# A change to a kernel

A Trainium2 kernel in raw Bass. Each change is traced through the code before it is run; then its result is given, and at the end why.

## The inputs

From the reference program:

~~~python
D_MODEL = 1024
BATCH = 1
SEQ = 256
DEPTH = 2
HEAD_DIM = 64
H_MLA = 8
H_MOBA = 8
MLA_WIDTH = H_MLA * HEAD_DIM
MOBA_WIDTH = H_MOBA * HEAD_DIM
D_MIX = MLA_WIDTH + MOBA_WIDTH
Q_LORA = 256
KV_LORA = 128
NOPE_DIM = 64
ROPE_DIM = 32
V_DIM = HEAD_DIM
QK_DIM = NOPE_DIM + ROPE_DIM
ROPE_THETA = 10000.0
MOBA_BLOCK = 256
MOBA_TOPK = 3
Q_BLOCK = 128
MOBA_Q_CHUNK = 64
N_BUCKETS = 32
REL_MAX_DIST = 4096
EPS = 1e-6
IN_SPLITS = (Q_LORA, KV_LORA, ROPE_DIM, MLA_WIDTH, MOBA_WIDTH, MOBA_WIDTH, MOBA_WIDTH, MOBA_WIDTH)
IN_OFFSETS = (Q_LORA,
              Q_LORA + KV_LORA,
              Q_LORA + KV_LORA + ROPE_DIM,
              Q_LORA + KV_LORA + ROPE_DIM + MLA_WIDTH,
              Q_LORA + KV_LORA + ROPE_DIM + MLA_WIDTH + MOBA_WIDTH,
              Q_LORA + KV_LORA + ROPE_DIM + MLA_WIDTH + 2 * MOBA_WIDTH,
              Q_LORA + KV_LORA + ROPE_DIM + MLA_WIDTH + 3 * MOBA_WIDTH)
GRID_W = 64
BLOCK = 128
NA_HEADS = 8
NA_ROW_K = 8
NA_COL_K = 16
def setup_inputs(seed=0):
    out = dict(first_inputs(seed))
    for name, value in second_inputs(seed + 1).items():
        if name != "x":
            out[name + "_2"] = value
    return out
def setup_inputs(seed=0):
    import zlib
    import numpy as np
    out = dict(_drawn_inputs(seed))
    spreads = {}
    factors = {'norm_g': 4.2,
     'b_ada': 2.977,
     'mla_q_norm_g': 8.0,
     'mla_kv_norm_g': 3.878,
     'mla_q_g': 8.0,
     'mla_k_g': 8.0,
     'moba_q_g': 8.0,
     'moba_k_g': 8.0,
     'sw_sink_2': 21.624,
     'ffn2_post_g_2': 9.765,
     'ffn1_pre_g_2': 6.285,
     'ffn1_post_g_2': 8.0,
     'mix_pre_g_2': 2.815,
     'diff_lambda_k1_2': 7.085,
     'diff_subln_g_2': 4.478,
     'b_gate_2': 5.745,
     'mix_post_g_2': 4.425}
    for name, (base, spread) in spreads.items():
        noise = np.random.default_rng([zlib.crc32(name.encode()), seed]).standard_normal(out[name].shape)
        drawn = base * np.exp(spread * noise) if base else spread * noise
        out[name] = __import__('jax').numpy.asarray(drawn.astype(out[name].dtype))
    for name, factor in factors.items():
        out[name] = (out[name] * factor).astype(out[name].dtype)
    return out
~~~

## The kernel

This version passes the check below. Parts that the changes do not touch are left out, as marked.

~~~python
from contextlib import ExitStack
import numpy as np
import concourse.bass as bass
from concourse import mybir
F = mybir.dt.float32
R = mybir.dt.float32r
I32 = mybir.dt.int32
ALU = mybir.AluOpType
ACT = mybir.ActivationFunctionType
AX = mybir.AxisListType.X
DM = 1024
NL = 2
# ... lines 13 to 16 left out
NW = 5
AHEAD = 3
C_ID, C_CAUS, C_SW, C_NA, C_COS, C_SIN, C_INV, C_ZERO, C_ONE, C_OH = (
    0, 128, 384, 768, 832, 960, 1088, 1104, 1360, 1488)
C_END = C_OH + 512
# ... lines 22 to 49 left out
class Op:
    def __init__(self, eng, fn, after, sem):
        self.eng, self.fn, self.after, self.sem = eng, fn, after, sem
        self.val, self.mark = 0, sem is not None
class Queues:
    def __init__(self):
        self.q = {n: [] for n in ("pe", "act", "dve", "pool", "sp")}
    def put(self, eng, fn, after, sem=None):
        op = Op(eng, fn, [a for a in after if a is not None], sem)
# ... lines 59 to 62 left out
    def number(self, sems):
        for eng, ops in self.q.items():
            n = 0
            for op in ops:
                if op.sem is None and op.mark:
# ... lines 68 to 70 left out
    def replay(self, eng, e):
        seen = {}
        for op in self.q[eng]:
            for a in op.after:
                sem = a.sem if a.sem is not None else self.sems[a.eng]
# ... lines 76 to 79 left out
            if op.sem is not None:
# ... lines 81 to 85 left out
        self.ap, self.free = ap, []
# ... lines 87 to 89 left out
    def get(self):
        self.n += 1
        return self.items[(self.n - 1) % len(self.items)]
# ... lines 93 to 95 left out
        self.ready = {}
        self.last = []
def program(nc, d, out):
    ctx = ExitStack()
    with ctx:
# ... lines 101 to 104 left out
        banks = [Bank(ctx.enter_context(nc.psum_tensor(f"pb{i}", [128, 512], F))[:, :]) for i in range(8)]
# ... lines 106 to 119 left out
        scratch = nc.dram_tensor("bias_scratch", (8, 512), F, kind="Internal").ap()
# ... lines 121 to 146 left out
def build(nc, d, out, q, plan, recording, banks, raw, wh, wl, xt_h, xt_l, h, cst, rows, cols, bc, st,
          s_raw, s_aux, scratch, sb, ov):
    tag = "r" if recording else ""
    def tile(where, name, shape, dt=F):
        return sb(name + tag, shape, dt, where)
    def mm(o, a, b, start, stop, after=()):
        return q.put("pe", lambda e: e.matmul(o, a, b, start=start, stop=stop), after)
    ident = cst[:, C_ID:C_ID + 128]
    def tr(o, a, after=()):
        n = a.shape[0]
        return q.put("pe", lambda e: e.transpose(o, a, ident[0:n, 0:n]), after)
    def act(o, a, func=ACT.Copy, after=(), **kw):
        return q.put("act", lambda e: e.activation(o, a, func, **kw), after)
    def ts(o, a, s1, s2, op0, op1, after=()):
        if op1 is None:
            return q.put("dve", lambda e: e.tensor_scalar(o, a, s1, None, op0), after)
        return q.put("dve", lambda e: e.tensor_scalar(o, a, s1, s2, op0, op1), after)
    def stt(o, a, s, b, op0, op1, after=()):
        return q.put("dve", lambda e: e.scalar_tensor_tensor(out=o, in0=a, scalar=s, in1=b, op0=op0, op1=op1), after)
    def tt(o, a, b, op, after=(), eng="dve"):
        return q.put(eng, lambda e: e.tensor_tensor(o, a, b, op), after)
    def ttr(o, a, b, scale, init, op0, op1, acc, after=()):
        return q.put("dve", lambda e: e.tensor_tensor_reduce(
            out=o, in0=a, in1=b, scale=scale, scalar=init, op0=op0, op1=op1, accum_out=acc), after)
    def copy(o, a, after=(), eng="dve"):
        return q.put(eng, lambda e: e.tensor_copy(o, a), after)
    def recip(o, a, after=()):
        return q.put("dve", lambda e: e.reciprocal(o, a), after)
    def red(o, a, op, after=()):
        return q.put("dve", lambda e: e.tensor_reduce(o, a, AX, op), after)
    counts = {}
    def dma(eng, o, a, name, after=()):
        s = s_aux[name]
        op = q.put(eng, lambda e: e.dma_start(o, a), after, s)
        counts[name] = counts.get(name, 0) + 16
        op.val = counts[name]
        return op
# ... lines 184 to 203 left out
    def issue_splits(upto):
        while state["split"] <= min(upto, len(plan) - 1):
# ... lines 206 to 213 left out
            free = last_use.get(w - NW)
# ... lines 215 to 246 left out
    rot = Ring(banks[4:7])
# ... lines 248 to 250 left out
    def fill():
        pace["credit"] += pace["rate"]
        while pace["credit"] >= 1 and filler:
            pace["credit"] -= 1
            filler.pop(0)()
        if not filler:
            pace["credit"] = 0.0
    def over(chunks):
        pace["rate"], pace["credit"] = len(filler) / chunks, 0.0
# ... lines 260 to 266 stand in the diff
        last = [None, None]
        for c0 in range(0, nk, per):
            kk = min(per, nk - c0)
            c, hi, lo, hop, lop = take(wv[:, c0:c0 + kk, n0:n0 + n], kk, n)
            if hi is None or lo is None:
                lo = hi
            for t in range(2):
                o = pair[t].ap[:, 0:n]
                for k in range(kk):
                    first, final = c0 + k == 0, c0 + k == nk - 1
                    kx = k0 + c0 + k
                    xh = x.hi[:, kx, t * 128:t * 128 + 128]
                    xl = x.lo[:, kx, t * 128:t * 128 + 128]
                    need = list(x.ready[kx]) + [hop, lop] + (pair[t].free if first else [])
                    mm(o, xh, hi[:, k, :], first, False, need)
# ... lines 282 to 289 stand in the diff
    def to_xt(src, nch, x, c0, after, scale=1.0, cscale=None, affine=None, tmp=None):
        for c in range(0, nch, 2):
            m = min(2, nch - c)
            b = rot.get()
            for j in range(m):
                for t in range(2):
                    o = b.ap[:, j * 256 + t * 128:j * 256 + t * 128 + 128]
                    p = tr(o, src(c + j, t), after=after(c + j, t) + b.free)
            if affine is not None:
                reads = []
                for j in range(m):
                    a, s = affine(c + j)
                    v = tmp.get()
                    m1 = ts(v, b.ap[:, j * 256:j * 256 + 256], a, s, ALU.mult, ALU.add, after=[p])
                    hop = act(x.hi[:, c0 + c + j, :], v, after=[m1] + x.last)
                    lop = tt(x.lo[:, c0 + c + j, :], v, x.hi[:, c0 + c + j, :].bitcast(F), ALU.subtract,
                             after=[hop] + x.last)
                    x.ready[c0 + c + j] = (hop, lop)
                    reads = [m1]
                b.free = reads
            elif cscale is not None:
                for j in range(m):
                    hop = act(x.hi[:, c0 + c + j, :], b.ap[:, j * 256:j * 256 + 256], scale=cscale(c + j),
                              after=[p] + x.last)
                for j in range(m):
                    lop = stt(x.lo[:, c0 + c + j, :], b.ap[:, j * 256:j * 256 + 256], cscale(c + j),
                              x.hi[:, c0 + c + j, :].bitcast(F), ALU.mult, ALU.subtract, after=[hop] + x.last)
                    x.ready[c0 + c + j] = (hop, lop)
                b.free = [lop]
            else:
                v = b.ap[:, 0:m * 256].rearrange("p (c n) -> p c n", n=256)
                hi, lo = x.hi[:, c0 + c:c0 + c + m, :], x.lo[:, c0 + c:c0 + c + m, :]
                hop = act(hi, v, scale=scale, after=[p] + x.last)
                lop = stt(lo, v, scale, hi.bitcast(F), ALU.mult, ALU.subtract, after=[hop] + x.last)
                for j in range(m):
                    x.ready[c0 + c + j] = (hop, lop)
                b.free = [lop]
    stat_no = [0]
    def stat(n):
        a = stat_no[0]
        if a % 768 + n > 768:
            a = (a // 768 + 1) * 768
        stat_no[0] = a + n
        return st[:, a % 768:a % 768 + n]
    halves = cols[:, 126:127]
    def rstd(ss, n, width, after):
        v = stat(n)
        a = ts(v, ss, 1.0 / width, EPS, ALU.mult, ALU.add, after=after)
        r = stat(n)
        return r, tt(r, v, halves.to_broadcast([128, n]) if n > 1 else halves, ALU.pow, after=[a, zc], eng="pool")
# ... lines 340 to 353 left out
    ld_x = dma("act", h[:, :, :], d["x"].rearrange("b (t p) n -> p (b t) n", p=128), "x")
    bc_of = {}
    at = 0
    for name, w in (("mla_q_g", 96), ("mla_k_g", 96), ("moba_q_g", 64), ("moba_k_g", 64),
# ... lines 358 to 361 left out
        ld_bc = dma("pool", bc[:, at:at + NL * w],
                    bass.AP(tensor=a.tensor, offset=0, ap=[[0, 128], [1, NL * w]]), "bc")
        at += NL * w
    def bvec(name, l):
        a, w = bc_of[name]
        return bc[:, a + l * w:a + l * w + w]
# ... lines 368 to 373 left out
    b.free = [mk_ccol]
    b1 = ExitStack()
    ov.enter_context(b1)
    th = Ring([tile(b1, f"th{i}", [128, 512]) for i in range(2)])
    th_free = {}
    z0 = tile(b1, "z0", [128, 2, 416])
    mq = tile(b1, "mq", [128, 2, 768])
    mkv = tile(b1, "mkv", [128, 2, 1024])
    mk = tile(b1, "mk", [128, 2, 768])
    qkv = tile(b1, "qkv", [128, 2, 1536])
    sg = tile(b1, "sg", [128, 2, DM])
# ... lines 385 to 390 left out
    mod = tile(b1, "mod", [128, 2, 32])
# ... lines 392 to 399 left out
    xn = ob
# ... lines 401 to 409 left out
    def ada(l, j0, j1, pair_, steps):
        wv = d["w_ada"][l].rearrange("(c p) n -> p c n", p=128)
        row_bank, col_bank = pair_
        def one(j, kq):
            c, hi, lo, hop, lop = take(wv[:, 2 * kq:2 * kq + 2, j * 512:j * 512 + 512], 2, 512)
            lo = hi if lo is None else lo
            for k in range(2):
                kx = 2 * kq + k
                mm(row_bank.ap[:, :], cst8[:, kx, 0:128], hi[:, k, :], kx == 0, False,
                   after=[hop, mk_c] + row_bank.free)
                p = mm(row_bank.ap[:, :], cst8[:, kx, 1:129], lo[:, k, :], False, kx == 7, after=[lop])
# ... lines 421 to 423 left out
            v = th.get()
            a = act(v[0:2, :], row_bank.ap[0:2, :], after=[p] + th_free.get(id(v), []))
            row_bank.free = [a]
            ada.turn.append((j, v, a))
            th_free[id(v)] = [a]
        def turn_row():
            j, v, a = ada.turn.pop(0)
            for f in range(4):
                p = mm(col_bank.ap[:, j * 4 + f:j * 4 + f + 1], v[0:2, f * 128:f * 128 + 128],
                       cst[0:2, C_ONE:C_ONE + 1], True, True, after=[a, ld_cst] + col_bank.free)
            th_free[id(v)] = [p]
            ada.last = p
        for j in range(j0, j1):
            for kq in range(4):
                steps.append(lambda j=j, kq=kq: one(j, kq))
                if kq == 0 and j > j0:
                    steps.append(turn_row)
        steps.append(turn_row)
    ada.turn = []
    def ada_cols(l, j0, j1, pair_):
        bcol = cols[:, row_of["b_ada"] + l * 24 + j0 * 4:row_of["b_ada"] + l * 24 + j1 * 4]
        a = tt(mod[:, l, j0 * 4:j1 * 4], pair_[1].ap[:, j0 * 4:j1 * 4], bcol, ALU.add, after=[ada.last, mk_cols])
        pair_[1].free = [a]
        return a
    gpair = gem.get()
    start_steps = []
# ... lines 450 to 455 stand in the diff
    posf = stat(2)
    a = copy(posf, posi[:, :], after=[ld_pos])
    A0, A1, A2, A3 = (ang[:, i, :] for i in range(4))
    angi = ang[:, 4, :].bitcast(I32)
    TWO_PI = 2.0 * np.pi
    P1 = float(np.float32(6.28125))
    P2 = float(np.float32(TWO_PI - 6.28125))
    P3 = float(np.float32(TWO_PI - 6.28125 - np.float64(np.float32(TWO_PI - 6.28125))))
    for t in range(2):
        a = ts(A0[:, t * 16:t * 16 + 16], cst[:, C_INV:C_INV + 16], posf[:, t:t + 1], None, ALU.mult, None,
# ... lines 466 to 468 left out
    for which in range(2):
        shift = 0.25 if which == 0 else 0.0
        a = ts(A1, A0, 1.0 / TWO_PI, shift, ALU.mult, ALU.add, after=prev)
        a = copy(angi, A1, after=[a])
        a = copy(A1, angi, after=[a])
        a = stt(A2, A1, -P1, A0, ALU.mult, ALU.add, after=[a])
        a = stt(A3, A1, -P2, A2, ALU.mult, ALU.add, after=[a])
        a = stt(A2, A1, -P3, A3, ALU.mult, ALU.add, after=[a])
        a = ts(A3, A2, 2.0 * shift * np.pi, float(np.float32(3.1415925)), ALU.add, ALU.min, after=[a])
        a = ts(ang[:, 5 + which, :], A3, float(np.float32(-3.1415925)), None, ALU.max, None, after=[a])
        prev = [a]
        turns.append(a)
    for at, which, sign in ((0, 0, 1.0), (16, 0, 1.0), (32, 1, -1.0), (48, 1, 1.0)):
        v = ang[:, 5 + which, :].rearrange("p (t f) -> p t f", t=2)
        mk_rope = act(rope[:, :, at:at + 16], v, ACT.Sin, after=[turns[which]], scale=sign)
    cg, gp = tile(b1, "cg", [128, 8]), tile(b1, "gp", [128, 4])
    one_cg = q.put("pool", lambda e: e.memset(cg[:, :], 1.0), ())
    for l in L:
        for j, nm in enumerate(("moba_q_g", "moba_k_g", "mla_q_g", "mla_k_g")):
            a = d[nm]
            for r in range(2 if j < 2 else 1):
                ld_cg = dma("pool", cg[64 * r:64 * r + 64, 4 * l + j:4 * l + j + 1],
                            bass.AP(tensor=a.tensor, offset=l * a.shape[1], ap=[[1, 64], [1, 1]]), "cg", after=[one_cg])
    mk_gp = tt(gp[:, :], cg[:, 0:8:2], cg[:, 1:8:2], ALU.mult, after=[ld_cg])
    b = rot.get()
# ... lines 494 to 519 stand in the diff
            b = rot.get()
            pb = pbuf.get()
            outs = []
            pr = units[t][i]
# ... lines 524 to 529 stand in the diff
                s = pb[:, j * 256:j * 256 + nk]
# ... lines 531 to 545 stand in the diff
            pb, outs = hold[k]
            b = rot.get()
            pt = ptbuf.get()
            if "combine" in pr[0]:
                srcs = [(pb[:, 0:256], 256)]
            else:
                srcs = [(pb[:, j * 256:j * 256 + 256], pr[j]["nk"]) for j in range(2)]
            for j, (s, nk) in enumerate(srcs):
                for c in range(nk // 128):
                    p = tr(b.ap[:, j * 256 + c * 128:j * 256 + c * 128 + 128], s[:, c * 128:c * 128 + 128],
                           after=outs + b.free)
            pfree[id(pb)] = [p]
            nk, m = srcs[0][1], len(srcs)
            o = pt[:, :].rearrange("p (j n) -> p j n", n=256)[:, 0:m, 0:nk]
            i_ = b.ap[:, :].rearrange("p (j n) -> p j n", n=256)[:, 0:m, 0:nk]
            a = turn_evac(o, i_, [p] + ptfree.get(id(pt), []))
            b.free = [a]
            hold[k] = (pt, a, m, nk)
        def values(k):
            t, i = line[k]
            pt, a, m, nk = hold[k]
            for j in range(m):
                u = units[t][i][j]
                o = obank.ap[:, u["o"] * u["dv"]:u["o"] * u["dv"] + u["dv"]]
                for c in range(nk // 128):
                    p = mm(o, pt[:, j * 256 + c * 128:j * 256 + c * 128 + 128], u["v"](c), c == 0,
                           c == nk // 128 - 1, after=[a] + u["vready"] + obank.free)
            ptfree[id(pt)] = [p]
            if i == len(units[t]) - 1:
# ... lines 575 to 580 stand in the diff
        def step(k):
            if 1 <= k <= n:
                join(k - 1)
            if 2 <= k <= n + 1:
                turn(k - 2)
            if k < n:
                scores(k)
# ... lines 588 to 592 left out
        return act(o, i, after=after)
    def by_dve(o, i, after):
        return copy(o, i, after=after)
# ... lines 596 to 599 left out
    def squares(src, nh, hd, after):
        v = th.get()
        w = v[:, 0:nh * hd]
        a = act(w, src, ACT.Square, after=after + th_free.get(id(v), []))
        ss = stat(nh)
        r = red(ss, w.rearrange("p (h d) -> p h d", d=hd), ALU.add, after=[a])
        th_free[id(v)] = [r]
        return ss, r
    def bh(v, nh, hd):
# ... lines 609 to 626 stand in the diff
        ready = {}
        def evac_to(dst, key, scale=None):
            def f(t, ps, op):
                kw = {} if scale is None else {"scale": scale[t]}
                a = act(dst(t), ps, after=[op], **kw)
                ready[key, t] = a
                return [a]
            return f
        gemm(x, 0, 8, w_in, 0, 416, evac_to(lambda t: z0[:, t, :], "z"))
        crd = []
        for t in range(2):
            (s1, a1), (s2, a2) = squares(z0[:, t, 0:256], 1, 256, [ready["z", t]]), squares(
# ... lines 639 to 648 stand in the diff
        def moba_norm(nm, off, t):
            s = qkv[:, t, off:off + 512]
# ... lines 651 to 657 stand in the diff
            a1 = tt(r3[:, :, 0:16], v[:, :, 16:32], bg(rope[:, t, 32:48], nh), ALU.mult,
                    after=after + [mk_rope] + th_free.get(id(w), []))
            a2 = tt(r3[:, :, 16:32], v[:, :, 0:16], bg(rope[:, t, 48:64], nh), ALU.mult, after=after)
            a3 = tt(v, v, bg(rope[:, t, 0:32], nh), ALU.mult, after=[a1, a2])
            a4 = tt(v, v, r3, ALU.add, after=[a3])
            th_free[id(w)] = [a4]
            return a4
# ... lines 665 to 681 stand in the diff
            v = th.get()
            kn = kvv[:, :, 0:64]
            a = act(v[:, :].rearrange("p (h d) -> p h d", d=64), kn, ACT.Square,
                    after=[ready["kv0", t], ready["kv1", t]] + th_free.get(id(v), []))
            a = red(ssk, v[:, :].rearrange("p (h d) -> p h d", d=64), ALU.add, after=[a])
            th_free[id(v)] = [a]
            ssr = stat(1)
            kr = z0[:, t, 384:416]
            a_r = act(krg[:, t, 32:64], kr, ACT.Square, after=[ready["z", t]], accum_out=ssr)
            sst = stat(8)
            a = ts(sst, ssk, ssr, None, ALU.add, None, after=[a, a_r])
# ... lines 693 to 700 stand in the diff
            got = None
            for j in range(0, nblk, 2):
                m = min(2, nblk - j)
                b = rot.get()
                for i in range(m):
                    for t in range(2):
                        p = tr(b.ap[0:width, i * 256 + t * 128:i * 256 + t * 128 + 128], src(j + i, t),
                               after=after(t) + b.free)
                got = act(dst[0:width, j:j + m, :],
                          b.ap[0:width, 0:m * 256].rearrange("p (c n) -> p c n", n=256), after=[p] + war, scale=scale)
                b.free = [got]
            return got
        o_ready = {}
        def head_out(off, key):
            def f(t, ps, sums, last, outs):
                rec = stat(8)
                a = recip(rec, sums, after=outs)
                o3 = ob[:, t, off:off + 512].rearrange("p (h d) -> p h d", d=64)
                o = tt(o3, ps.rearrange("p (h d) -> p h d", d=64), bh(rec, 8, 64), ALU.mult, after=[a, last])
                o_ready[key, t] = o
                return [o]
            return f
        def evac_silu(off):
            def f(t, ps, op):
                v = th.get()
                a = act(v[:, :], ps, ACT.Tanh, after=[op] + th_free.get(id(v), []), scale=0.5)
                o = stt(sg[:, t, off:off + 512], v[:, :], 1.0, ps, ALU.add, ALU.mult, after=[a])
                th_free[id(v)] = [o]
                ready["g", off, t] = o
                return [o]
            return f
# ... lines 732 to 742 stand in the diff
            mk_mbias = tt(mbias[:, :, :], gv[:, :, ::-1], caus.unsqueeze(1).to_broadcast([128, 8, 256]), ALU.add,
                          after=[ld_gv, ld_cst])
        kq = turn_heads(lambda j, t: qkv[:, t, j * 128:j * 128 + 128], 4, qt, 128, lambda t: [nb["qb", t]], [])
        kk_ = turn_heads(lambda j, t: qkv[:, t, 512 + j * 128:512 + j * 128 + 128], 4, kt, 128,
                         lambda t: [nb["kb", t]], [mk_gp], scale=gp[:, 2 * l:2 * l + 1])
        vr = [ready["vb", 0], ready["vb", 1]]
        def moba_unit(hh, t):
            rows_ = slice(64 * (hh % 2), 64 * (hh % 2) + 64)
            nk = 128 * (t + 1)
            return {"q": qt[rows_, hh // 2, t * 128:t * 128 + 128], "k": kt[rows_, hh // 2, 0:nk], "nk": nk,
                    "bias": mbias[:, hh, 128 - 128 * t:256], "nscale": -0.125, "ready": [kq, kk_],
                    "bready": [mk_mbias], "dv": 64, "o": hh, "si": hh, "vready": vr,
                    "v": lambda k: qkv[:, k, 1024 + hh * 64:1024 + hh * 64 + 64]}
        filler += attention(pair(moba_unit, same_rows), head_out(512, "moba"), pbuf, ptbuf, by_act)
        over(8)
        gemm(xc, 0, 2, d["mla_w_uq"][l], 0, 512, evac_to(lambda t: mq[:, t, 0:512], "q0"))
        gemm(xc, 0, 2, d["mla_w_uq"][l], 512, 256, evac_to(lambda t: mq[:, t, 512:768], "q1"))
# ... lines 760 to 766 stand in the diff
            if filler:
                mixed.append(filler.pop(0))
        filler.extend(mixed)
        over(4)
        gemm(x, 0, 8, w_in, 416, 512, evac_silu(0))
        drain()
        moba_done = o_ready["moba", 1]
        kq2 = turn_heads(lambda j, t: mq[:, t, j * 96:j * 96 + 96], 8, qt, 96, lambda t: nm_["q", t], [moba_done])
        kk2 = turn_heads(lambda j, t: mk[:, t, j * 96:j * 96 + 96], 8, kt, 96, lambda t: nm_["k", t], [moba_done, mk_gp],
                         scale=gp[0:96, 2 * l + 1:2 * l + 2])
        kvr = [ready["kv0", 0], ready["kv1", 0], ready["kv0", 1], ready["kv1", 1]]
        def mla_unit(hh, t):
            nk = 128 * (t + 1)
            sc, sc_ops = qsc[t]
            return {"q": qt[0:96, hh, t * 128:t * 128 + 128], "k": kt[0:96, hh, 0:nk], "nk": nk,
                    "bias": caus[:, 128 - 128 * t:256], "nscale": sc[:, hh:hh + 1], "ready": [kq2, kk2],
# ... lines 783 to 786 left out
        gemm(x, 0, 8, w_in, 2464, 512, evac_silu(512))
        if l == 0:
# ... lines 789 to 791 left out
            more.append(lambda: mods.append(ada_cols(0, 4, 6, gpair)))
            ada(1, 0, 6, gpair, more)
            more.append(lambda: mods.append(ada_cols(1, 0, 6, gpair)))
            mods = []
            for s in more:
                s()
                fill()
# ... lines 799 to 818 left out
        def evac_out(n0, l=l):
            def f(t, ps, op):
                v = th.get()
                a = tt(v[:, :], ps, gate[:, n0:n0 + 512], ALU.mult, after=[op, g_cp] + th_free.get(id(v), []))
                o = tt(h[:, t, n0:n0 + 512], h[:, t, n0:n0 + 512], v[:, :], ALU.add, after=[a])
                th_free[id(v)] = [o]
                h_new[t, n0] = o
                return [a]
            return f
        for n0 in (0, 512):
            gemm(x, 0, 8, d["w_out"][l], n0, 512, evac_out(n0))
        h_ready = [[h_new[t, 0], h_new[t, 512]] for t in range(2)]
# ... lines 831 to 833 left out
    th = Ring([tile(b2, f"ti{i}", [128, 512]) for i in range(3)])
# ... lines 835 to 840 left out
    def bcast(name, l, n0, n, phase=None):
# ... lines 842 to 847 left out
    def pre_norm(g_name, l, hr):
        to_xt(lambda c, t: h[:, t, c * 128:c * 128 + 128], 8, x, 0, lambda c, t: hr[t],
              cscale=lambda c: col(g_name, 8 * l + c))
        rs = []
        for t in range(2):
            ss = stat(2)
# ... lines 854 to 859 left out
            sm = stat(1)
# ... lines 861 to 864 left out
        for t in range(2):
            r, ro = rs[t]
            a = ts(keep[:, t:t + 1], r, 1.0, None, ALU.mult, None, after=[ro])
            a1 = ts(keep[:, 2 + t:3 + t], r, 0.5, None, ALU.mult, None, after=[ro])
# ... lines 869 to 872 left out
    def post_norm(yg, g_name, l, factor, hr):
        i, g, g_op = bcast(g_name, l, 0, DM)
        ss = stat(4)
        got, part = {}, {}
        def evac(n0):
            def f(t, ps, op):
                v = th.get()
                k = 2 * t + n0 // 512
                a = act(v[:, :], ps, ACT.Square, after=[op] + th_free.get(id(v), []), accum_out=ss[:, k:k + 1])
                th_free[id(v)] = [a]
                o = tt(yg[:, t, n0:n0 + 512], ps, g[:, n0:n0 + 512], ALU.mult, after=[op, a, g_op])
                got[t, n0] = (a, o)
                if n0 == 0:
                    m = stat(1)
                    part[t] = (m, ts(m, ss[:, k:k + 1], 1.0 / (DM * factor * factor), EPS / (factor * factor),
                                     ALU.mult, ALU.add, after=[a]))
                ring_free[i] = [o]
                return [o]
            return f
        def finish():
            rs = []
# ... lines 894 to 907 left out
    def ffn(l, hr, pre, w_gu, w_down, post):
        keep, kr = pre_norm(pre, l, hr)
        fx = ExitStack()
        big = XT(tile(fx, f"big_h{l}{pre}", [128, 22, 256], R), tile(fx, f"big_l{l}{pre}", [128, 22, 256], R))
        big.last = list(settled)
# ... lines 913 to 918 left out
        for j in range(6):
# ... lines 920 to 922 left out
            def ev_gate(t, ps, op, sgv=sgv, s_ok=s_ok, n=n):
                v = th.get()
                a = act(v[:, 0:n], ps, ACT.Tanh, after=[op] + kr[t] + th_free.get(id(v), []),
                        scale=keep[:, 2 + t:3 + t])
# ... lines 927 to 943 left out
        evac, finish = post_norm(yg, post, l, 0.5, hr)
        filler.append(pend.pop(0))
        for n0 in (0, 512):
# ... lines 947 to 950 left out
    def mixer(l, hr):
        keep, kr = pre_norm("mix_pre_g_2", l, hr)
# ... lines 953 to 961 left out
        xb = XT(tile(mx, f"xb_h{l}", [128, 4, 256], R), tile(mx, f"xb_l{l}", [128, 4, 256], R))
        xb.last = list(settled)
        pbufs = Ring([tile(mx, f"p2_{i}{l}", [128, 512]) for i in range(3)])
        pts = Ring([tile(mx, f"pt2_{i}{l}", [128, 512]) for i in range(2)])
        w_in = d["w_in_2"][l]
        ready = {}
# ... lines 968 to 974 left out
            def f(t, ps, op):
                for o, i in zip(dst(t), src(ps)):
                    a = act(o, i, after=[op] + kr[t] + ev.war, scale=keep[:, t:t + 1])
                ready[key, t] = a
                return [a]
            return f
        ev.war = list(settled)
        def turn2(src, nblk, dst, after, war):
            got = None
            for j in range(0, nblk, 2):
# ... lines 985 to 990 left out
                got = act(dst[:, j:j + m, :], b.ap[:, 0:m * 256].rearrange("p (c n) -> p c n", n=256),
# ... lines 992 to 995 left out
        def head_out(key):
            def f(t, ps, sums, last, outs):
                rec = stat(8)
                a = recip(rec, sums, after=outs)
                o = tt(O[:, t, :].rearrange("p (h d) -> p h d", d=64), ps.rearrange("p (h d) -> p h d", d=64),
                       bh(rec, 8, 64), ALU.mult, after=[a, last] + xb_turned + settled)
                o_ready[key, t] = [o]
                return [o]
            return f
        xb_turned = []
        for i, nm in enumerate(("qa", "ka", "va")):
            gemm(x, 0, 8, w_in, i * 512, 512, ev(lambda t, i=i: [A[:, t, i * 512:i * 512 + 512]], nm))
        mask = cst[:, C_NA:C_NA + 64].unsqueeze(1).to_broadcast([128, 48, 64])
        mk_nab = stt(nab[:, :, :], G[:, :, ::-1], 8.0, mask, ALU.mult, ALU.add, after=[g_ld[-1]] + settled)
        ra = turn2(lambda j, t: A[:, t, j * 128:j * 128 + 128], 4, qts[0], lambda t: [ready["qa", t]], settled)
        rb_ = turn2(lambda j, t: A[:, t, 512 + j * 128:512 + j * 128 + 128], 4, kts[0],
                    lambda t: [ready["ka", t]], settled)
        nabh = nab[:, :, :].rearrange("p (h u) w -> p h (u w)", u=6)
        def na_unit(hh, t):
            rw = slice(64 * (hh % 2), 64 * (hh % 2) + 64)
            return {"q": qts[0][rw, hh // 2, t * 128:t * 128 + 128], "k": kts[0][rw, hh // 2, :], "nk": 256,
                    "bias": nabh[:, hh, (2 - 2 * t) * 64:(2 - 2 * t) * 64 + 256], "nscale": -0.125,
                    "ready": [ra, rb_], "bready": [mk_nab], "dv": 64, "o": hh, "si": hh, "vready": [ready["va", 0], ready["va", 1]],
# ... lines 1019 to 1021 left out
        def rope2(v, nh, t, after):
            cosb = bg(cst[:, C_COS + t * 64:C_COS + t * 64 + 64], nh)
            sinb = cst[:, C_SIN + t * 64:C_SIN + t * 64 + 64]
            w = th.get()
            r3 = w[:, 0:nh * 64].rearrange("p (h d) -> p h d", d=64)
            a1 = tt(r3[:, :, 0:32], v[:, :, 32:64], bg(sinb[:, 0:32], nh), ALU.mult,
                    after=after + th_free.get(id(w), []))
            a2 = tt(r3[:, :, 32:64], v[:, :, 0:32], bg(sinb[:, 32:64], nh), ALU.mult, after=after)
            a3 = tt(v, v, cosb, ALU.mult, after=[a1, a2])
            a4 = tt(v, v, r3, ALU.add, after=[a3])
            th_free[id(w)] = [a4]
# ... lines 1033 to 1038 stand in the diff
                def ev_gate(t, ps, op):
                    v = th.get()
                    a = stt(v[:, :], ps, keep[:, t:t + 1], bgt, ALU.mult, ALU.add,
                            after=[op, b_op] + kr[t] + th_free.get(id(v), []))
                    w = sgt.get()
                    a2 = act(w[:, :], v[:, :], ACT.Tanh, after=[a] + sgt_free.get(id(w), []), scale=0.5)
                    th_free[id(v)] = [a2]
# ... lines 1046 to 1048 left out
                def ev_y(t, ps, op):
                    w, a2 = tg[t]
                    m = merged[:, t, n0:n0 + 512]
                    if n == 0:
                        o = stt(m, w[:, :], 1.0, ps, ALU.add, ALU.mult, after=[op, a2, mk_nab])
                        sgt_free[id(w)] = [o]
                        out_[t, n0] = o
                        return [o]
                    a = stt(w[:, :], w[:, :], 1.0, ps, ALU.add, ALU.mult, after=[op, a2])
                    o = tt(m, m, w[:, :], ALU.add, after=[a, m_ready[t, n0]])
# ... lines 1059 to 1067 stand in the diff
        sgt = Ring([tile(mx, f"mg{i}{l}", [128, 512]) for i in range(3)])
        sgt_free = {}
        gemm(x, 0, 8, w_in, 1536, 512, ev(
            lambda t: [B[:, t, 0:512].rearrange("p (j g d) -> p g j d", j=4, g=2)], "qb",
            lambda ps: [ps.rearrange("p (g j d) -> p g j d", g=2, j=4)]))
        gemm(x, 0, 8, w_in, 2048, 256, ev(lambda t: [B[:, t, 512:768]], "kvb"))
        drain()
# ... lines 1075 to 1077 left out
        def sw_rope(t):
            rq[t] = [rope2(B[:, t, 0:512].rearrange("p (h d) -> p h d", d=64), 8, t, [ready["qb", t]]),
                     rope2(B[:, t, 512:640].rearrange("p (h d) -> p h d", d=64), 2, t, [ready["kvb", t]])]
        def sw_turn():
            sw_ready.append(turn2(lambda j, t: B[:, t, j * 128:j * 128 + 128], 4, qts[1], lambda t: rq[t], settled))
            sw_ready.append(turn2(lambda j, t: B[:, t, 512:640], 1, kts[1], lambda t: rq[t], settled))
        def sw_unit(hh, t):
            g = hh // 4
            rw = slice(64 * g, 64 * g + 64)
            return {"q": qts[1][rw, hh % 4, t * 128:t * 128 + 128], "k": kts[1][rw, 0, :], "nk": 256,
                    "bias": cst[:, C_SW + 128 - 128 * t:C_SW + 384 - 128 * t], "nscale": -0.125, "ready": sw_ready,
                    "bready": [ld_cst, mk_sink], "dv": 64, "o": hh, "si": hh,
                    "vready": [ready["kvb", 0], ready["kvb", 1]], "sink": sinks[:, hh:hh + 1],
# ... lines 1091 to 1097 left out
        ro = {}
        def c_rope(nm, off, t):
            ro[nm, t] = [rope2(A[:, t, off:off + 512].rearrange("p (h d) -> p h d", d=64), 8, t, [ready[nm, t]])]
        for i, nm in enumerate(("qc", "kc")):
# ... lines 1102 to 1114 left out
        def combine(pb, outs, sums):
# ... lines 1116 to 1118 left out
            a1 = tt(f, rc[:, 1:2], neg_lam, ALU.mult, after=[a, mk_lam])
            a2 = ts(pb[:, 256:512], pb[:, 256:512], f, None, ALU.mult, None, after=[a1])
            a3 = stt(pb[:, 0:256], pb[:, 0:256], rc[:, 0:1], pb[:, 256:512], ALU.mult, ALU.add, after=[a2, a])
# ... lines 1122 to 1130 left out
        def diff_out(t, ps, sums, last, outs):
            v = th.get()
            a = act(v[:, :], ps, ACT.Square, after=[last] + th_free.get(id(v), []))
            ss = stat(4)
# ... lines 1135 to 1153 left out
        evac, finish = post_norm(yg, "mix_post_g_2", l, 1.0, hr)
        for n0 in (0, 512):
# ... lines 1156 to 1160 left out
        def f(t, ps, sums, last, outs):
            rec = stat(8)
            a = recip(rec, sums, after=outs)
            o = tt(B[:, t, 0:512].rearrange("p (h d) -> p h d", d=64), ps.rearrange("p (h d) -> p h d", d=64),
                   bh(rec, 8, 64), ALU.mult, after=[a, last])
            o_ready["b", t] = [o]
            return [o]
# ... lines 1168 to 1172 left out
    for l in L:
        stat_sink[l] = sk[:, l * 8:l * 8 + 8]
        es = []
# ... lines 1176 to 1183 left out
        ex = stat(2)
# ... lines 1185 to 1189 left out
    for l in L:
        h_ready, settled = ffn(l, h_ready, "ffn1_pre_g_2", "ffn1_w_gu_2", "ffn1_w_down_2", "ffn1_post_g_2")
        h_ready, settled = mixer(l, h_ready)
        h_ready, settled = ffn(l, h_ready, "ffn2_pre_g_2", "ffn2_w_gu_2", "ffn2_w_down_2", "ffn2_post_g_2")
# ... lines 1194 to 1220 left out
~~~

## The check

Each version is built for the chip and then run in the instruction-level simulator with its race detector on. The run must end, and the outputs must be finite and agree with the reference within bounds. A version can fail by a data race, a semaphore race, a deadlock, NaN or inf, wrong values, a read of memory that it has not written, or a refusal by the build. The simulator fills memory that was never written with NaN and refuses most reads of bytes that still belong to an earlier tile.

## Change 1, to the kernel above

~~~diff
--- before.py
+++ after.py
@@ -260,7 +260,7 @@
     def drain():
         while filler:
             filler.pop(0)()
-    def gemm(x, k0, nk, w, n0, n, evac, filling=True):
+    def gemm(x, k0, nk, w, n0, n, evac, mid=None):
         wv = w.rearrange("(c p) n -> p c n", p=128)
         pair = gem.get()
         per = 1024 // n
@@ -282,8 +282,9 @@
                     mm(o, xh, lo[:, k, :], False, False)
                     last[t] = mm(o, xl, hi[:, k, :], False, final)
             done(c, last[1])
-            if filling:
-                fill()
+            if mid is not None and c0 == per:
+                mid()
+            fill()
         x.last = [last[1]]
         for t in range(2):
             pair[t].free = evac(t, pair[t].ap[:, 0:n], last[t])
@@ -450,6 +451,9 @@
     ada(0, 0, 4, gpair, start_steps)
     for s in start_steps[:6]:
         s()
+    relb = tile(b1, "relb", [32, 8])
+    ld_rel = dma("pool", relb[:, :], d["rel_bias"], "g")
+    ld_oh = dma("act", mq[0:32, 0, 0:512], d["consts"][0:32, C_OH:C_END], "oh")
     for t in range(2):
         ld_pos = dma("pool", posi[:, t:t + 1], bass.AP(tensor=d["positions"].tensor, offset=128 * t, ap=[[1, 128], [1, 1]]),
                      "pos")
@@ -494,26 +498,26 @@
     p = tr(b.ap[:, 0:126], rows[0:126, :], after=[ld_id, ld_c, ld_rows] + b.free)
     mk_cols = copy(cols[:, 8:126], b.ap[:, 8:126], after=[p])
     b.free = [mk_cols]
-    for s in start_steps[6:]:
+    h_ready = [[ld_x], [ld_x]]
+    def rows_norm():
+        rs = []
+        for t in range(2):
+            ss = stat(1)
+            a = act(xn[:, t, :], h[:, t, :], ACT.Square, after=h_ready[t] + x.last, accum_out=ss)
+            rs.append(rstd(ss, 1, DM, [a]))
+        return [ts(xn[:, t, :], h[:, t, :], r, None, ALU.mult, None, after=[ro]) for t, (r, ro) in enumerate(rs)]
+    for s in start_steps[6:12]:
+        s()
+    xready = rows_norm()
+    for s in start_steps[12:]:
         s()
     a_mod = ada_cols(0, 0, 4, gpair)
-    b = rot.get()
-    relb = tile(b1, "relb", [32, 8])
-    ld_oh = dma("act", mq[0:32, 0, 0:512], d["consts"][0:32, C_OH:C_END], "oh")
-    ld_rel = dma("pool", relb[:, :], d["rel_bias"], "g")
-    p = mm(b.ap[0:8, :], relb[:, :], mq[0:32, 0, 0:512], True, True, after=[ld_rel, ld_oh] + b.free)
-    rb = mk[0:8, 0, 0:512]
-    a = act(rb, b.ap[0:8, :], scale=8.0, after=[p])
-    b.free = [a]
-    a = dma("pool", scratch, rb, "scr", after=[a])
-    ld_scr = a
-    gv = sg[:, :, :].rearrange("p t (h u) -> p (t h) u", u=256)
     caus = cst[:, C_CAUS:C_CAUS + 256]
     def attention(units, o_dst, pbuf, ptbuf, turn_evac):
         line = [(t, i) for t in range(2) for i in range(len(units[t]))]
         n = len(line)
         sums = [stat(8), stat(8)]
-        hold = {}
+        hold, sinks_of = {}, {}
         done_exp = [[], []]
         def scores(k):
             t, i = line[k]
@@ -524,6 +528,7 @@
             for j, u in enumerate(pr):
                 last = mm(b.ap[:, j * 256:j * 256 + u["nk"]], u["q"], u["k"], True, True, after=u["ready"] + b.free)
             b.free = []
+            tops, late = [], []
             for j, u in enumerate(pr):
                 nk = u["nk"]
                 m = stat(1)
@@ -531,15 +536,18 @@
                 r = ttr(s, b.ap[:, j * 256:j * 256 + nk], u["bias"], u["nscale"], u.get("sink", 3e38),
                         ALU.add, ALU.min, m, after=[last] + u["bready"] + pfree.get(id(pb), []))
                 b.free.append(r)
+                tops.append((s, m, r))
+            for u, (s, m, r) in zip(pr, tops):
                 sm = sums[t][:, u["si"]:u["si"] + 1]
                 ex = act(s, s, ACT.Exp, after=[r], scale=-1.0, bias=m, accum_out=sm)
                 if "sink" in u:
                     es = stat(1)
                     e1 = act(es, u["sink"], ACT.Exp, after=[r], scale=-1.0, bias=m)
-                    done_exp[t].append(tt(sm, sm, es, ALU.add, after=[ex, e1]))
+                    late.append((sm, es, [ex, e1]))
                 outs.append(ex)
             done_exp[t] += outs
             hold[k] = (pb, outs)
+            sinks_of[k] = late
         def turn(k):
             t, i = line[k]
             pr = units[t][i]
@@ -575,6 +583,8 @@
                 obank.free = o_dst(t, obank.ap, sums[t], p, done_exp[t])
         def join(k):
             t, i = line[k]
+            for sm, es, ops in sinks_of[k]:
+                done_exp[t].append(tt(sm, sm, es, ALU.add, after=ops))
             if "combine" in units[t][i][0]:
                 pb, outs = hold[k]
                 hold[k] = (pb, units[t][i][0]["combine"](pb, outs, sums[t][:, 2 * i:2 * i + 2]))
@@ -609,18 +619,13 @@
         return v.unsqueeze(2).to_broadcast([128, nh, hd])
     def bg(v, nh):
         return v.unsqueeze(1).to_broadcast([128, nh, v.shape[1]])
-    h_ready = [[ld_x], [ld_x]]
     xtmp = Ring([dg[:, 0:256], dg[:, 256:512]])
     for l in L:
         ac = tile(b1, f"ac{l}", [128, 8])
         g8 = cols[:, row_of["norm_g"] + l * 8:row_of["norm_g"] + l * 8 + 8]
         mk_a = stt(ac[:, :], mod[:, l, 8:16], 1.0, g8, ALU.add, ALU.mult, after=[a_mod, mk_cols])
-        xready = []
-        for t in range(2):
-            ss = stat(1)
-            a = act(xn[:, t, :], h[:, t, :], ACT.Square, after=h_ready[t] + x.last, accum_out=ss)
-            r, ro = rstd(ss, 1, DM, [a])
-            xready.append(ts(xn[:, t, :], h[:, t, :], r, None, ALU.mult, None, after=[ro]))
+        if l:
+            xready = rows_norm()
         to_xt(lambda c, t: xn[:, t, c * 128:c * 128 + 128], 8, x, 0, lambda c, t: [xready[t]],
               affine=lambda c, ac=ac, l=l: (ac[:, c:c + 1], mod[:, l, c:c + 1]), tmp=xtmp)
         w_in = d["w_in"][l]
@@ -639,10 +644,19 @@
                 z0[:, t, 256:384], 1, 128, [ready["z", t]])
             r1, o1 = rstd(s1, 1, 256, [a1])
             r2, o2 = rstd(s2, 1, 128, [a2])
+            crd.append((r1, o1, r2, o2))
+        for t, (r1, o1, r2, o2) in enumerate(crd):
             n1 = ts(z0[:, t, 0:256], z0[:, t, 0:256], r1, None, ALU.mult, None, after=[o1])
             n2 = ts(z0[:, t, 256:384], z0[:, t, 256:384], r2, None, ALU.mult, None, after=[o2])
-            crd.append([n1, n2])
+            crd[t] = [n1, n2]
         if l == 0:
+            b = rot.get()
+            p = mm(b.ap[0:8, :], relb[:, :], mq[0:32, 0, 0:512], True, True, after=[ld_rel, ld_oh] + b.free)
+            rb = mk[0:8, 0, 0:512]
+            a = act(rb, b.ap[0:8, :], scale=8.0, after=[p])
+            b.free = [a]
+            ld_scr = dma("pool", scratch, rb, "scr", after=[a])
+            gv = sg[:, :, :].rearrange("p t (h u) -> p (t h) u", u=256)
             ld_gv = dma("pool", gv, bass.AP(tensor=scratch.tensor, offset=0, ap=[[1, 128], [512, 8], [1, 256]]), "gv",
                         after=[ld_scr])
         nb = {}
@@ -651,7 +665,7 @@
             ss, a = squares(s, 8, 64, [ready[nm, t]])
             r, ro = rstd(ss, 8, 64, [a])
             s3 = s.rearrange("p (h d) -> p h d", d=64)
-            nb[nm, t] = tt(s3, s3, bh(r, 8, 64), ALU.mult, after=[ro])
+            return lambda: nb.update({(nm, t): tt(s3, s3, bh(r, 8, 64), ALU.mult, after=[ro])})
         def rope1(v, nh, t, after):
             w = th.get()
             r3 = w[:, 0:nh * 32].rearrange("p (h d) -> p h d", d=32)
@@ -665,17 +679,19 @@
         nm_ = {}
         qsc = {}
         def mla_q(t):
+            got = [ready["q0", t], ready["q1", t]]
+            ss = stat(8)
+            for z in range(2):
+                v = th.get()
+                a = act(v[:, 0:384], mq[:, t, 384 * z:384 * z + 384], ACT.Square, after=got + th_free.get(id(v), []))
+                a = red(ss[:, 4 * z:4 * z + 4], v[:, 0:384].rearrange("p (h d) -> p h d", d=96), ALU.add, after=[a])
+                th_free[id(v)] = [a]
+            r, ro = rstd(ss, 8, 96, [a])
+            qr = mq[:, t, :].rearrange("p (h d) -> p h d", d=96)[:, :, 64:96]
+            a = tt(qr, qr, bg(bvec("mla_q_g", l)[:, 64:96], 8), ALU.mult, after=got + [ld_bc])
+            nm_["q", t] = [rope1(qr, 8, t, [a])]
             sc = stat(8)
-            got = [ready["q0", t], ready["q1", t]]
-            os_ = []
-            for z in range(2):
-                s1, a1 = squares(mq[:, t, 384 * z:384 * z + 384], 4, 96, got)
-                r1, o1 = rstd(s1, 4, 96, [a1])
-                os_.append(ts(sc[:, 4 * z:4 * z + 4], r1, -(96 ** -0.5), None, ALU.mult, None, after=[o1]))
-            qsc[t] = (sc, os_)
-            qr = mq[:, t, :].rearrange("p (h d) -> p h d", d=96)[:, :, 64:96]
-            a = tt(qr, qr, bg(bvec("mla_q_g", l)[:, 64:96], 8), ALU.mult, after=got + os_ + [ld_bc])
-            nm_["q", t] = [rope1(qr, 8, t, [a])]
+            qsc[t] = (sc, [ts(sc, r, -(96 ** -0.5), None, ALU.mult, None, after=[ro])])
         def mla_k(t):
             kvv = mkv[:, t, :].rearrange("p (h d) -> p h d", d=128)
             ssk = stat(8)
@@ -693,8 +709,11 @@
             r, ro = rstd(sst, 8, 96, [a])
             a2 = tt(krg[:, t, 0:32], kr, bvec("mla_k_g", l)[:, 64:96], ALU.mult, after=[ld_bc, ready["z", t]])
             a3 = rope1(krg[:, t, 0:32].unsqueeze(1), 1, t, [a2])
+            nm_["kr", t] = (kn, r, ro, a3)
+        def mla_k2(t):
+            kn, r, ro, a3 = nm_["kr", t]
             kv = mk[:, t, :].rearrange("p (h d) -> p h d", d=96)
-            a = tt(kv[:, :, 0:64], kn, bh(r, 8, 64), ALU.mult, after=[ro])
+            a = tt(kv[:, :, 0:64], kn, bh(r, 8, 64), ALU.mult, after=[ro, mk_mbias])
             b_ = tt(kv[:, :, 64:96], bg(krg[:, t, 0:32], 8), bh(r, 8, 32), ALU.mult, after=[a3, ro])
             nm_["k", t] = [a, b_]
         def turn_heads(src, nblk, dst, width, after, war, scale=1.0):
@@ -732,11 +751,11 @@
         gemm(x, 0, 8, w_in, 928, 512, evac_to(lambda t: qkv[:, t, 0:512], "qb"))
         to_xt(lambda c, t: z0[:, t, c * 128:c * 128 + 128], 3, xc, 0, lambda c, t: crd[t],
               cscale=lambda c, l=l: col("mla_q_norm_g", 2 * l + c) if c < 2 else col("mla_kv_norm_g", l))
-        moba_norm("qb", 0, 0)
-        moba_norm("qb", 0, 1)
+        for f in [moba_norm("qb", 0, t) for t in range(2)]:
+            f()
         gemm(x, 0, 8, w_in, 1440, 512, evac_to(lambda t: qkv[:, t, 512:1024], "kb"))
-        moba_norm("kb", 512, 0)
-        moba_norm("kb", 512, 1)
+        for f in [moba_norm("kb", 512, t) for t in range(2)]:
+            f()
         gemm(x, 0, 8, w_in, 1952, 512, evac_to(lambda t: qkv[:, t, 1024:1536], "vb"))
         drain()
         if l == 0:
@@ -760,7 +779,8 @@
         gemm(xc, 2, 1, d["mla_w_ukv"][l], 0, 512, evac_to(lambda t: mkv[:, t, 0:512], "kv0"))
         gemm(xc, 2, 1, d["mla_w_ukv"][l], 512, 512, evac_to(lambda t: mkv[:, t, 512:1024], "kv1"))
         mixed = []
-        prep = [lambda: mla_q(0), lambda: mla_q(1), lambda: mla_k(0), lambda: mla_k(1)]
+        prep = [lambda: mla_q(0), lambda: mla_q(1), lambda: mla_k(0), lambda: mla_k(1), lambda: mla_k2(0),
+                lambda: mla_k2(1)]
         while filler or prep:
             if prep:
                 mixed.append(prep.pop(0))
@@ -1033,6 +1053,8 @@
             return a4
         def branch(n, o_src, oready):
             out_ = {}
+            def turn_o():
+                to_xt(lambda c, t: o_src[:, t, c * 128:c * 128 + 128], 4, xb, 0, lambda c, t: oready[t])
             for n0 in (0, 512):
                 i, bgt, b_op = bcast("b_gate_2", l, n * DM + n0, 512)
                 tg = {}
@@ -1059,9 +1081,7 @@
                     sgt_free[id(w)] = [o]
                     out_[t, n0] = o
                     return [a]
-                gemm(x, 0, 8, w_in, 3840 + n * DM + n0, 512, ev_gate)
-                if n0 == 0:
-                    to_xt(lambda c, t: o_src[:, t, c * 128:c * 128 + 128], 4, xb, 0, lambda c, t: oready[t])
+                gemm(x, 0, 8, w_in, 3840 + n * DM + n0, 512, ev_gate, mid=turn_o if n0 == 0 else None)
                 gemm(xb, 0, 4, d["w_branch_2"][l, n], n0, 512, ev_y)
             m_ready.update(out_)
         m_ready = {}
~~~

### Trace

1. Hunks in order.
- `gemm` loses `filling`, gains `mid`, called at `c0 == per`; `fill()` becomes unconditional.
- `relb`, `ld_rel` (sem "g") and `ld_oh` (sem "oh", into `mq[0:32, 0, 0:512]`) move to just after the first six start steps.
- `rows_norm` (writes `xn`, reads `h`) runs after start step 12. The bias matmul block leaves this place.
- Attention: all `ttr` first, then the exps. The sink add moves to `join` through `sinks_of`.
- Layer loop: `rows_norm()` only for l=1. `crd` is built in two loops. The bias matmul, `rb` and the `scratch` DMA now follow the z0 gemm.
- `moba_norm` returns a closure. `mla_q` uses one `rstd` for eight heads and drops `os_` from the rope wait. `mla_k` splits, and `mla_k2` adds `mk_mbias`.
- `branch`: `turn_o` runs inside the gate gemm.

2. `mid` arithmetic. The gate gemm has n=512, so `per = 1024 // n` = 2 and nk=8: c0 = 0, 2, 4, 6. `c0 == per` holds exactly once, at c0=2, so `to_xt` is emitted once, before `gemm(xb, ...)` reads `x.ready[kx]`. The open accumulation sits in `pair[t]`, a `gem` bank pair. The transposes go to `rot = Ring(banks[4:7])`. Whether `gem` holds only banks 0 to 3 is in an unprinted line, but ordinary attention fillers already put rot-bank matmuls between chunks, so the separation does not rest on `mid`. The first matmul of a group clears written-bits only in its own bank.

3. Can `turn_o` collide with a filler inside `rot`? `scores` and `turn` each take a bank, and before returning leave `b.free` as the readers (`b.free.append(r)`, `b.free = [a]`). `to_xt` leaves `b.free = [lop]`. No bank is half used when `mid()` runs. For the writes to `xb`, `hop` and `lop` carry `x.last`, which the previous branch's last `gemm(xb, ...)` set. The n0=512 gemm passes `mid=None`, so `xb` keeps its contents for the second `gemm(xb, ...)`.

4. Is `oready[t]` present one `fill()` after the branch begins, where it used to have four? The calls to `branch` are left out. A printed `drain()` stands after the "kvb" gemm and finishes the first attention. The calls for branches 1 and 2 cannot be checked from print. This stays a small residue. A hidden caller with `filling=` would likewise fail; none is printed.

5. `ld_oh` early: who touches `mq` between the DMA and the matmul? Printed writers are `evac_to(lambda t: mq[...], "q0")` and "q1", and `mla_q`, all later. Afterwards `act(rb, ..., after=[p])` makes the ACT queue wait for the matmul, and the q0 evacuation is an ACT op behind that wait, so the overwrite is ordered. Whether `ang` aliases `mq` is unprinted. The matmul waits `[ld_rel, ld_oh] + b.free`. K=32 and M=8, fp32 operands, start partition 0: legal.

6. Semaphore "g": `ld_rel` has its cumulative value from `dma`. Between the new issue place and the new wait, the printed DMAs use "pos", "cg" and "oh". No printed "g" DMA falls between, so no other increment can meet the wait.

7. `rb = mk[0:8, 0, 0:512]` is written by ACT, read by `ld_scr`, then `ld_gv` waits `ld_scr`. Who overwrites `mk`? Only `mla_k2`, after `mk_mbias`, which waits `ld_gv`. `mk_mbias` is assigned after the "vb" gemm and its drain, before `prep` exists; at l=1 the name still holds the layer-0 op. `gv` lies in `sg`, whose next writer is the DVE `stt` of `evac_silu`, emitted after `mk_mbias` on DVE and after a wait on a later Tanh. The DVE `mla_k2` wait on `mk_mbias` also completes that read before the silu gemm.

8. Start steps: `ada(0,0,4)` yields 4 + 3·5 + 1 = 20 steps, so slices [:6], [6:12], [12:] cover each once. `rows_norm` reads `h` after `ld_x`, `x.last` is the initial list, and `rstd` waits `zc`. `zc` is assigned in an unprinted line, likely in one of the unprinted ranges after `rstd` and before the new call. `mk_cols` copies columns 8:126, so `halves` at 126 is untouched. The ts into `xn` follows pow, which follows Square: ordered. At l=1 the closure reads the rebound `h_ready` and `x.last` of the w_out gemm.

9. Attention: for a pair, r0 and r1 are both issued, then ex0 waits r0 and ex1 waits r1; the tuples carry each unit's own `s, m, r`. `pb` halves are disjoint. Sink: `late` holds `(sm, es, [ex, e1])`. Step 1 calls `join(0)`; a middle step k=9 joins 8; step n joins n-1. With 4 pairs per t, `join(3)` runs in step 4 and `turn(3)` in step 5. `values(3)` needs the `pt` from `turn`, so it follows the turn. Thus `done_exp[0]` contains every sink add before `o_dst` receives it. Units without a sink give an empty list, so no KeyError.

10. `mla_q`: with `os_` gone, does anything order the Square reads of `mq` before the in-place `tt(qr, qr, ...)`? `red` for z=1 has `after=[a]`, the z=1 Square. It stands earlier on the DVE queue, so DVE has waited for that ACT op. ACT is strict FIFO by the Trainium skill's engine text, "PSUM — Partial Sum Buffer", so z=0 precedes it. The WAR is closed.

11. Same function: `rstd(ss, 8, 96, [a])` names only the second red. Is columns 0:4 visible? The Trainium skill, "VectorE: DVE Perf Modes", says a read-after-write on DVE needs a semaphore, or one intervening op. The wait is on the second red, later on the same queue than the first, which itself had to wait for the z=1 Square; in-order completion covers the first. The ring `th` of two: v0, v1, then rope takes v0 with `th_free` = first red. Widths 384 of 512 and 8 outputs agree. `sc` is -(96^-0.5)·r over 8 columns, still a list of ops in `qsc[t]`.

12. `crd`: squares at t=0 and t=1 cycle `th` through `th_free`. The in-place `ts` waits o1 or o2, which follow the Square. `crd[t] = [n1, n2]` is replaced before `to_xt` uses it. `moba_norm` closures bind their own `s3, r, ro, t`, and are called before `turn_heads` reads `nb`. `mla_k2` gets `kn, r, ro, a3` from `nm_["kr", t]`, set by the earlier `prep` entry; stat columns held are few against 768.

13. Deadlock: every `after` names an op already put, so emission order is a valid execution order. `ld_scr` on the Pool queue waits an ACT op emitted earlier; later pows only queue behind it.

14. Weighing: no printed line gives a fault. The riskiest new access is the in-place rope write to `mq` without `os_`, closed by `red(..., after=[a])` ahead of it on DVE. What remains is the hidden `branch` callers and hidden aliases of `mq`. The forecast is a pass.

Verdict before the run: it passes the check (chance of passing: 86 in 100).

### Result

The version failed with a data race.

~~~text
RaceCondition: Single-core race (core 0)
READ(ac0) without proper synchronization with prior op WRITE(ac0) which is DVE instruction #50, but this READ is only synchronized with DVE instructions through #49.
Prior Instruction I-4597 : DVE TensorScalarPtr wait:S[s_dve]>=49 out=[dt.float32@ac0_set:[[8, 128], [1, 8]]] in=[dt.float32@mod_set+8:[[64, 128], [1, 8]], 1, dt.float32@cols_set+8:[[128, 128], [1, 8]]] op0=AluOpType.add reverse0=False op1=AluOpType.mult reverse1=False apply_transpose=False is_tensor_scalar_addr=False is_scalar_tensor_tensor=True is_tensor_tensor_scan=False negate_second_output=False 
Current Instruction I-4599 : DVE TensorScalarPtr wait:S[s_pe]>=23 out=[dt.float32@dg_set:[[512, 128], [1, 256]]] in=[dt.float32@pb6_set:[[512, 128], [1, 256]], dt.float32@ac0_set:[[8, 128], [1, 1]], dt.float32@mod_set:[[64, 128], [1, 1]]] op0=AluOpType.mult reverse0=False op1=AluOpType.add reverse1=False apply_transpose=False is_tensor_scalar_addr=False is_scalar_tensor_tensor=False is_tensor_tensor_scan=False negate_second_output=False  update:S[s_dve]++1
~~~

## Trying a fix

The message says that `m1` in `to_xt` reads `ac0` on DVE knowing DVE only through #49, while `mk_a`, the `stt` writing `ac0`, is #50. The writer waited for `s_dve` 49; the reader waits only for `s_pe` 23. Nothing names `mk_a`. Before the change, the `ts` into `xn` followed it on DVE, so `xready`, then transpose `p`, covered it. Now `xready = rows_norm()` runs at l=0 among the start steps, before `mk_a`, so that chain proves nothing about it. At l=1 `rows_norm()` still follows. A repair can carry `mk_a` into the wait before `m1`. The affine call's `after` list does so and keeps the early `rows_norm`. The other printed affine inputs, `mod` and `cols`, are waited for by `mk_a`; no second such slip shows.

~~~diff
--- before.py
+++ after.py
@@ -627,5 +627,5 @@
         if l:
             xready = rows_norm()
-        to_xt(lambda c, t: xn[:, t, c * 128:c * 128 + 128], 8, x, 0, lambda c, t: [xready[t]],
+        to_xt(lambda c, t: xn[:, t, c * 128:c * 128 + 128], 8, x, 0, lambda c, t: [xready[t], mk_a],
               affine=lambda c, ac=ac, l=l: (ac[:, c:c + 1], mod[:, l, c:c + 1]), tmp=xtmp)
         w_in = d["w_in"][l]
~~~

Each transpose now waits for `mk_a`, and `m1` waits for the last transpose `p`, so the write of `ac0` is complete before its read. The wait names an earlier DVE op, so it adds no cycle, and it adds no storage. `mk_a` gains one numbered increment, which `number` assigns. The remaining risk is a second fault hidden by this early stop, in the moved bias block, the late sink adds or `turn_o`; their printed waits appear complete. Chance of passing: 85 in 100.

The patched version passed the check.

The run confirms that the `after` list with `mk_a` removes the reported race, and the check finds no second fault, though the patched version was not run on a chip. It cures the fault with more order than needed: layer 0's transposes wait for `mk_a`, though only `m1` reads `ac0`. `after=[p]` of `m1` could take the wait. The try calls `cols` an affine input; the tuple is `(ac[:, c:c + 1], mod[:, l, c:c + 1])`.

## Why change 1 failed

The deciding rule is in the Trainium skill, "VectorE: DVE Perf Modes": DVE order does not make a same-engine read-after-write safe. Before the change the transposes waited for DVE ops emitted after the `stt` into `ac`, so their completion covered it. The page measured a `[P,1]` scalar read stale between two consecutive DVE ops, which is this form, with no DVE op printed between. A chip can be harmed; whether the PE wait would hide it is not run.

The trace in hindsight. Step 8 followed the move of `rows_norm` and wrote "follows pow, which follows Square: ordered", but checked only what the moved code needs, not what its old position supplied. No step visits `mk_a`, `ac` or the `after=[p]` of `m1`. The printed lines showed the gap: `mk_a` stands directly above `if l:`, and at layer 0 `lambda c, t: [xready[t]]` now names ops older than `mk_a`.

Step 11 recalled the very page rule for a DVE read-after-write but applied it to the `red` outputs alone. Step 14 then wrote that no printed line gives a fault, which is false, and called the `mq` rope write the riskiest access, which was the wrong place.

Step 9 has a slip: with 4 pairs per `t`, n is 8, and `if 1 <= k <= n` means k=9 joins nothing; the last join is `join(7)` at k=8. Its conclusion about the sink adds stands. Step 7 also misplaces `mla_k2`: it is put in `filler` and emitted by the `fill()` calls inside `gemm(x, 0, 8, w_in, 416, 512, evac_silu(0))`, not before that gemm. It still precedes the gemm's evacuation, so the order on `sg` stands.

To carry over. When a change moves DVE ops earlier, find every later read, on DVE or on another engine, that was covered only because it waited on those ops, directly or through another engine. List the DVE writes now left behind the moved ops, and check that each read of them, above all a `[P,1]` scalar, is still covered by a wait, its own or one passed on by the other engine.
